# Layer 1 dense PEER: gates of the first token tile scattered into a zeroed DRAM table, in place of one-hot matmuls

A Trainium2 kernel in Tile, reviewed for correctness before it was run.

## The reference

~~~python
import jax, jax.numpy as jnp
from jax import lax
import numpy as np
D_MODEL = 1024
BATCH = 1
SEQ = 512
DEPTH = 2
DEC_BATCH = 8
DEC_SEQ = 16
PAST_LEN = 512
CHUNK = 64
N_EVEN = (DEPTH + 1) // 2
N_ODD = DEPTH // 2
RMS_EPS = 1e-6
CONV_DIM = D_MODEL // 2
CONV_WIDTH = 3
N_Q_HEADS = 8
N_KV_HEADS = 2
HEAD_DIM = 64
GQA_GROUP = N_Q_HEADS // N_KV_HEADS
ATTN_DIM = N_Q_HEADS * HEAD_DIM
KV_DIM = N_KV_HEADS * HEAD_DIM
WINDOW = 128
WINDOW_CHUNKS = WINDOW // CHUNK
BAND_KEYS = (WINDOW_CHUNKS + 1) * CHUNK
EVEN_SPLITS = [CONV_DIM, 2 * CONV_DIM, 3 * CONV_DIM, 3 * CONV_DIM + ATTN_DIM, 3 * CONV_DIM + ATTN_DIM + KV_DIM]
EVEN_IN_DIM = 3 * CONV_DIM + ATTN_DIM + 2 * KV_DIM
EVEN_MIX_DIM = CONV_DIM + ATTN_DIM
HGRN_EXPAND = 128
HGRN_HEADS = D_MODEL // HGRN_EXPAND
HGRN_DK = HGRN_EXPAND
HGRN_DV = D_MODEL // HGRN_HEADS
HGRN_BLOCK = 16
PEER_HEADS = 8
PEER_NKEYS = 128
PEER_N_EXPERTS = PEER_NKEYS * PEER_NKEYS
PEER_DKEY = 256
PEER_HALF = PEER_DKEY // 2
PEER_TOPK = 16
PEER_TOKEN_BLOCK = 128
kernel_name = 'hybrid_streaming_conv_swa_hgrn2_peer_step'
def rmsnorm(x, g):
    xf = x.astype(jnp.float32)
    y = xf * lax.rsqrt(jnp.mean(xf * xf, axis=-1, keepdims=True) + RMS_EPS)
    return (y * g.astype(jnp.float32)).astype(x.dtype)
def short_conv(u, buf, w):
    t = u.shape[1]
    up = jnp.concatenate([buf.astype(u.dtype), u], axis=1)
    y = w[0] * up[:, 0:t]
    for j in range(1, CONV_WIDTH):
        y = y + w[j] * up[:, j:j + t]
    return y, up[:, -(CONV_WIDTH - 1):]
def sink_attend(s, v, sinks, eq):
    sk = sinks.astype(jnp.float32).reshape(N_KV_HEADS, GQA_GROUP, 1, 1)
    m = jnp.maximum(jnp.max(s, axis=-1, keepdims=True), sk)
    p = jnp.exp(s - m)
    p = p / (jnp.sum(p, axis=-1, keepdims=True) + jnp.exp(sk - m))
    return jnp.einsum(eq, p.astype(v.dtype), v)
def swa_prompt(q, k, v, sinks):
    b, t = q.shape[:2]
    nc = t // CHUNK
    qc = q.reshape(b, nc, CHUNK, N_KV_HEADS, GQA_GROUP, HEAD_DIM)
    def band(z):
        zc = z.reshape(b, nc, CHUNK, N_KV_HEADS, HEAD_DIM)
        zp = jnp.pad(zc, ((0, 0), (WINDOW_CHUNKS, 0), (0, 0), (0, 0), (0, 0)))
        return jnp.concatenate([zp[:, j:j + nc] for j in range(WINDOW_CHUNKS + 1)], axis=2)
    kb, vb = band(k), band(v)
    key_chunk = jnp.arange(nc)[:, None] + (jnp.arange(BAND_KEYS) // CHUNK)[None, :] - WINDOW_CHUNKS
    valid = key_chunk >= 0
    s = jnp.einsum('bcqkgd,bcskd->bckgqs', qc, kb, preferred_element_type=jnp.float32) * (HEAD_DIM ** -0.5)
    s = jnp.where(valid[None, :, None, None, None, :], s, -jnp.inf)
    o = sink_attend(s, vb, sinks, 'bckgqs,bcskd->bcqkgd')
    return o.reshape(b, t, ATTN_DIM)
def swa_sample(q, k, v, k_cache, v_cache, sinks):
    b, t = q.shape[:2]
    kk = jnp.concatenate([k_cache.astype(k.dtype), k], axis=1)
    vv = jnp.concatenate([v_cache.astype(v.dtype), v], axis=1)
    qg = q.reshape(b, t, N_KV_HEADS, GQA_GROUP, HEAD_DIM)
    s = jnp.einsum('bqkgd,bskd->bkgqs', qg, kk, preferred_element_type=jnp.float32) * (HEAD_DIM ** -0.5)
    o = sink_attend(s, vv, sinks, 'bkgqs,bskd->bqkgd')
    return o.reshape(b, t, ATTN_DIM), kk[:, -WINDOW:], vv[:, -WINDOW:]
def even_mixer(xn, conv_buf, k_cache, v_cache, w_in, w_conv, q_gain, k_gain, sinks, w_out):
    b, t, _ = xn.shape
    z = xn @ w_in
    bg, cg, h, q, k, v = jnp.split(z, EVEN_SPLITS, axis=-1)
    conv_out, new_conv = short_conv(cg * h, conv_buf, w_conv)
    a_out = bg * conv_out
    q = rmsnorm(q.reshape(b, t, N_Q_HEADS, HEAD_DIM), q_gain)
    k = rmsnorm(k.reshape(b, t, N_KV_HEADS, HEAD_DIM), k_gain)
    v = v.reshape(b, t, N_KV_HEADS, HEAD_DIM)
    if k_cache is None:
        o = swa_prompt(q, k, v, sinks)
        new_k, new_v = k[:, -WINDOW:], v[:, -WINDOW:]
    else:
        o, new_k, new_v = swa_sample(q, k, v, k_cache, v_cache, sinks)
    mix = jnp.concatenate([a_out, o], axis=-1) @ w_out
    return mix, new_conv, new_k, new_v
def gla_blocks(q, k, v, logf, s0):
    b, t = q.shape[:2]
    L = HGRN_BLOCK
    n = -(-t // L)
    pad = n * L - t
    def blocks(z):
        zp = jnp.pad(z, ((0, 0), (0, pad), (0, 0), (0, 0)))
        return zp.reshape(b, n, L, z.shape[2], z.shape[3]).transpose(1, 0, 3, 2, 4)
    qb, kb, vb, fb = blocks(q), blocks(k), blocks(v), blocks(logf)
    causal = jnp.tril(jnp.ones((L, L), dtype=bool))
    def step(S, blk):
        qi, ki, vi, fi = blk
        cum = lax.cumsum(fi, axis=2)
        q_t = qi * jnp.exp(cum)
        k_t = ki * jnp.exp(-cum)
        A = jnp.where(causal, jnp.einsum('bhtd,bhsd->bhts', q_t, k_t), 0.0)
        o = jnp.einsum('bhts,bhse->bhte', A, vi) + jnp.einsum('bhtd,bhde->bhte', q_t, S)
        last = cum[:, :, -1:, :]
        S_new = jnp.exp(last[:, :, 0, :])[..., None] * S + jnp.einsum('bhsd,bhse->bhde', ki * jnp.exp(last - cum), vi)
        return S_new, o
    S, ob = lax.scan(step, s0, (qb, kb, vb, fb))
    o = ob.transpose(1, 0, 3, 2, 4).reshape(b, n * L, q.shape[2], v.shape[3])[:, :t]
    return o, S
def hgrn2_mixer(xn, state, w_in, lb_logits, layer, out_gain, w_out):
    b, t, _ = xn.shape
    z = xn @ w_in
    q, f, i, g = jnp.split(z, 4, axis=-1)
    lbs = jax.nn.softmax(lb_logits.astype(jnp.float32), axis=0)
    lbs = jnp.cumsum(lbs, axis=0) - lbs[0]
    lb = lbs[layer]
    fg = lb + (1.0 - lb) * jax.nn.sigmoid(f.astype(jnp.float32))
    logf = jnp.log(fg).reshape(b, t, HGRN_HEADS, HGRN_DK)
    kk = (1.0 - fg).reshape(b, t, HGRN_HEADS, HGRN_DK)
    qq = q.astype(jnp.float32).reshape(b, t, HGRN_HEADS, HGRN_DK)
    vv = i.astype(jnp.float32).reshape(b, t, HGRN_HEADS, HGRN_DV)
    o, S = gla_blocks(qq, kk, vv, logf, state.astype(jnp.float32))
    o = rmsnorm(o.reshape(b, t, D_MODEL).astype(xn.dtype), out_gain) * jax.nn.silu(g)
    return o @ w_out, S.astype(state.dtype)
def peer_ffn(xn, w_query, sub_keys, u_tab, v_tab):
    shape = xn.shape
    xf = xn.reshape(-1, D_MODEL)
    n = xf.shape[0]
    TB = PEER_TOKEN_BLOCK
    nb = -(-n // TB)
    xp = jnp.pad(xf, ((0, nb * TB - n), (0, 0))).reshape(nb, TB, D_MODEL)
    keys = sub_keys.astype(jnp.float32)
    def one_block(xb):
        q = (xb @ w_query).astype(jnp.float32).reshape(TB, PEER_HEADS, 2, PEER_HALF)
        s = jnp.einsum('thpd,hpkd->thpk', q, keys)
        sv, si = lax.top_k(s, PEER_TOPK)
        cand = sv[:, :, 0, :, None] + sv[:, :, 1, None, :]
        cand_idx = si[:, :, 0, :, None] * PEER_NKEYS + si[:, :, 1, None, :]
        cv, ci = lax.top_k(cand.reshape(TB, PEER_HEADS, PEER_TOPK * PEER_TOPK), PEER_TOPK)
        idx = jnp.take_along_axis(cand_idx.reshape(TB, PEER_HEADS, PEER_TOPK * PEER_TOPK), ci, axis=-1)
        gate = jax.nn.softmax(cv, axis=-1)
        u = jnp.take(u_tab, idx, axis=0)
        act = jax.nn.gelu(jnp.einsum('thkd,td->thk', u, xb).astype(jnp.float32), approximate=False)
        vr = jnp.take(v_tab, idx, axis=0)
        return jnp.einsum('thk,thkd->td', (gate * act).astype(xb.dtype), vr)
    y = lax.map(one_block, xp)
    return y.reshape(nb * TB, D_MODEL)[:n].reshape(shape)
def setup_inputs(seed: int = 0) -> dict:
    key = jax.random.key(seed)
    ks = jax.random.split(key, 22)
    f32 = jnp.float32
    def nrm(k, shape, scale):
        return scale * jax.random.normal(k, shape, f32)
    def gain(k, shape):
        return 1.0 + 0.01 * jax.random.normal(k, shape, f32)
    return {
        'x_prompt': nrm(ks[0], (BATCH, SEQ, D_MODEL), 1.0),
        'x_sample': nrm(ks[1], (DEC_BATCH, DEC_SEQ, D_MODEL), 1.0),
        'cache_conv': nrm(ks[2], (N_EVEN, DEC_BATCH, CONV_WIDTH - 1, CONV_DIM), 0.5),
        'cache_k': nrm(ks[3], (N_EVEN, DEC_BATCH, WINDOW, N_KV_HEADS, HEAD_DIM), 1.0),
        'cache_v': nrm(ks[4], (N_EVEN, DEC_BATCH, WINDOW, N_KV_HEADS, HEAD_DIM), 1.0),
        'state_hgrn': nrm(ks[5], (N_ODD, DEC_BATCH, HGRN_HEADS, HGRN_DK, HGRN_DV), 0.5),
        'norm_mix': gain(ks[6], (DEPTH, D_MODEL)),
        'norm_ffn': gain(ks[7], (DEPTH, D_MODEL)),
        'even_w_in': nrm(ks[8], (N_EVEN, D_MODEL, EVEN_IN_DIM), D_MODEL ** -0.5),
        'even_conv_w': nrm(ks[9], (N_EVEN, CONV_WIDTH, CONV_DIM), CONV_WIDTH ** -0.5),
        'even_q_gain': gain(ks[10], (N_EVEN, HEAD_DIM)),
        'even_k_gain': gain(ks[11], (N_EVEN, HEAD_DIM)),
        'even_sinks': nrm(ks[12], (N_EVEN, N_Q_HEADS), 0.5),
        'even_w_out': nrm(ks[13], (N_EVEN, EVEN_MIX_DIM, D_MODEL), EVEN_MIX_DIM ** -0.5),
        'hgrn_w_in': nrm(ks[14], (N_ODD, D_MODEL, 4 * D_MODEL), D_MODEL ** -0.5),
        'hgrn_lb': nrm(ks[15], (DEPTH, D_MODEL), 0.1),
        'hgrn_out_gain': gain(ks[16], (N_ODD, D_MODEL)),
        'hgrn_w_out': nrm(ks[17], (N_ODD, D_MODEL, D_MODEL), D_MODEL ** -0.5),
        'peer_w_query': nrm(ks[18], (DEPTH, D_MODEL, PEER_HEADS * PEER_DKEY), D_MODEL ** -0.5),
        'peer_sub_keys': nrm(ks[19], (DEPTH, PEER_HEADS, 2, PEER_NKEYS, PEER_HALF), PEER_HALF ** -0.5),
        'peer_u': nrm(ks[20], (DEPTH, PEER_N_EXPERTS, D_MODEL), D_MODEL ** -0.5),
        'peer_v': nrm(ks[21], (DEPTH, PEER_N_EXPERTS, D_MODEL), (PEER_HEADS * PEER_TOPK) ** -0.5),
    }
def reference(x_prompt, x_sample, cache_conv, cache_k, cache_v, state_hgrn, norm_mix, norm_ffn,
              even_w_in, even_conv_w, even_q_gain, even_k_gain, even_sinks, even_w_out,
              hgrn_w_in, hgrn_lb, hgrn_out_gain, hgrn_w_out,
              peer_w_query, peer_sub_keys, peer_u, peer_v):
    def run(x, conv_in, k_in, v_in, s_in):
        new_conv, new_k, new_v, new_s = [], [], [], []
        for l in range(DEPTH):
            j = l // 2
            xn = rmsnorm(x, norm_mix[l])
            if l % 2 == 0:
                mix, cb, kb, vb = even_mixer(
                    xn, conv_in[j], None if k_in is None else k_in[j], None if v_in is None else v_in[j],
                    even_w_in[j], even_conv_w[j], even_q_gain[j], even_k_gain[j], even_sinks[j], even_w_out[j])
                new_conv.append(cb)
                new_k.append(kb)
                new_v.append(vb)
            else:
                mix, sb = hgrn2_mixer(xn, s_in[j], hgrn_w_in[j], hgrn_lb, l, hgrn_out_gain[j], hgrn_w_out[j])
                new_s.append(sb)
            x = x + mix
            x = x + peer_ffn(rmsnorm(x, norm_ffn[l]), peer_w_query[l], peer_sub_keys[l], peer_u[l], peer_v[l])
        return x, jnp.stack(new_conv), jnp.stack(new_k), jnp.stack(new_v), jnp.stack(new_s)
    bp = x_prompt.shape[0]
    conv0 = jnp.zeros((N_EVEN, bp, CONV_WIDTH - 1, CONV_DIM), x_prompt.dtype)
    s0 = jnp.zeros((N_ODD, bp, HGRN_HEADS, HGRN_DK, HGRN_DV), x_prompt.dtype)
    y_prompt, conv_p, k_p, v_p, s_p = run(x_prompt, conv0, None, None, s0)
    y_sample, conv_s, k_s, v_s, s_s = run(x_sample, cache_conv, cache_k, cache_v, state_hgrn)
    return (y_prompt, y_sample, conv_p, k_p, v_p, s_p, conv_s, k_s, v_s, s_s)
_drawn_inputs = setup_inputs
def setup_inputs(seed=0):
    import zlib
    import numpy as np
    out = dict(_drawn_inputs(seed))
    spreads = {}
    factors = {'norm_mix': 3.361,
     'norm_ffn': 64.0,
     'even_q_gain': 38.638,
     'even_k_gain': 26.379,
     'even_sinks': 8.0,
     'hgrn_out_gain': 64.0}
    for name, (base, spread) in spreads.items():
        noise = np.random.default_rng([zlib.crc32(name.encode()), seed]).standard_normal(out[name].shape)
        drawn = base * np.exp(spread * noise) if base else spread * noise
        out[name] = __import__('jax').numpy.asarray(drawn.astype(out[name].dtype))
    for name, factor in factors.items():
        out[name] = (out[name] * factor).astype(out[name].dtype)
    return out
~~~

## The kernel before

This version passed the check below.

Parts that the change does not touch are left out, as marked.

~~~python
from contextlib import ExitStack
import concourse.bass as bass
import concourse.tile as tile
from concourse import mybir
from concourse._compat import with_exitstack
from concourse.masks import make_identity
F32 = mybir.dt.float32
F32R = mybir.dt.float32r
I32 = mybir.dt.int32
U32 = mybir.dt.uint32
U16 = mybir.dt.uint16
AF = mybir.ActivationFunctionType
OP = mybir.AluOpType
AX = mybir.AxisListType
EPS = 1e-6
NEG = -1e30
LOW = -3e38
NG = 6
NZ = 3
PACE = ((4,4,4,0)*10+(4,)*90,(3,))
THR = (1, 1, 1)
GM, GR, GS = ((4,),(1,)*40+(2,)*60), (8,8), (8,8)
KT = (1, 0)
LATER = 1000
ORDER = ('SSPSPSPSPSPPPPPPPPSPSPPPSPSPSPSS','SPPP'*50)
K0, SN = 56, (1,)
PS = 1000
SW2 = [('g', 'g', 'g')]
SB2 = ['s']
SW1, S1T = ('u4', 'uh', 'xa'), ('lay', 'lays', 'lay')
SHARE = (3, 3)
FR = (0, 1)
MK = 1
WB = dict(p=['y0','y1'],r=['y2','y3','s','y5'],o=['y4'])
KB = (0, 40)
LD = (1000, 0)
PO = (0, 1)
PEO = (0, 1)
LG = 4
DEEP = (54, 126)
LW = (1000, 1000)
RS = 0
SUM = dict(s=(None, "xn"), t=("vm", "vm"))
KQ = (-1, -1)
FE = ((12, 5, 72), (12, 5, 82))
class Group:
    def __init__(self, name, x, c0, n, tiles):
        self.name, self.x, self.c0, self.n, self.tiles = name, x, c0, n, tiles
    def xk(self, k):
        return self.x[:, k, self.c0:self.c0 + self.n]
@with_exitstack
def kernel_body(ctx: ExitStack, tc: tile.TileContext, t: dict):
    nc = tc.nc
    V, S, P, T, Y = nc.vector, nc.scalar, nc.gpsimd, nc.tensor, nc.sync
    con = ctx.enter_context(tc.tile_pool(name="con", bufs=1))
    sb = ctx.enter_context(tc.tile_pool(name="sb", bufs=1))
    ps = ctx.enter_context(tc.tile_pool(name="ps", bufs=1, space=bass.MemoryType.PSUM))
    dr = ctx.enter_context(tc.tile_pool(name="dr", bufs=1, space=bass.MemoryType.DRAM))
    BUFS = {"u4": 2, "uh": 2, "lo": 2, "v4": 4, "vh": 2, "w3": 2, "ge": 2, "g8": 2,
            "nat": 2, "g": NG, "sq": 2, "at": 2, "ai": 5, "vm": 1, "bt": 2, "bi": 2, "el": 2, "els": 2, "ln": 1,
            "gatea": 2, "mr": 1, "xa": 2, "xb": 4}
    def tl(tag, shape, dt=F32, name=None):
        return sb.tile(shape, dt, name=name or tag, tag=tag, bufs=BUFS.get(tag, 1))
    banks, turn = {}, {}
    def bank(tag):
        return ps.tile([128, 512], F32, name="p" + tag, tag=tag, bufs=1)
    def gps(who):
        turn[who] = turn.get(who, -1) + 1
        return bank(banks[who][turn[who] % len(banks[who])])
    cons = con.tile([128, 78], F32, name="cons")
    Y.dma_start(cons, t["cons"])
    gain = [cons[:, 8 * i:8 * i + 8] for i in range(4)]
    convw = cons[:, 32:44].rearrange("p (j c) -> p j c", c=4)
    og = cons[:, 46:54]
    lbl = cons[:, 54:70].rearrange("p (l c) -> p l c", c=8)
    sinks = cons[:, 70:78]
    xs = con.tile([128, 8, 128], F32, name="xs")
    Y.dma_start(xs, t["xT"][:, :, 512:640])
    xp = con.tile([128, 8, 512], F32, name="xp")
    Y.dma_start(xp, t["xT"][:, :, 0:512])
    GP = Group("p", xp, 0, 512, [(128 * i, "p", i) for i in range(4)])
    GS_ = Group("s", xs, 0, 128, [(0, "s", 0)])
    GT = Group("t", xp, 0, 128, [(0, "p", 0)])
    GA = Group("a", xp, 128, 384, [(128 * i, "p", i + 1) for i in range(3)])
    ident = con.tile([128, 128], F32, name="ident")
    make_identity(nc, ident)
    identr = con.tile([128, 128], F32R, name="identr")
    V.tensor_copy(identr, ident)
    ones = con.tile([128, 128], F32, name="ones")
    V.memset(ones, 1.0)
    ones2 = con.tile([128, 128], F32, name="ones2")
# ... lines 92 to 94 left out
    iota = con.tile([128, 128], F32, name="iota")
    P.iota(iota, pattern=[[1, 128]], base=0, channel_multiplier=0, allow_small_or_imprecise_dtypes=True)
    iota16 = iota[:, 0:16]
    qgain8 = con.tile([128, 1], F32, name="qgain8")
    V.tensor_scalar(qgain8, cons[:, 44:45], 0.125, None, op0=OP.mult)
    kgain = cons[:, 45:46]
    blk = con.tile([128, 128], F32, name="blk")
    P.memset(blk, 1.0)
    bview = blk.rearrange("p (b i) -> p b i", i=16)
    P.affine_select(bview, bview, pattern=[[-16, 8], [0, 16]], compare_op=OP.is_ge, fill=0.0,
                    base=0, channel_multiplier=1)
    P.affine_select(bview, bview, pattern=[[16, 8], [0, 16]], compare_op=OP.is_ge, fill=0.0,
                    base=15, channel_multiplier=-1)
    trib = con.tile([128, 128], F32, name="trib")
    P.affine_select(trib, blk, pattern=[[1, 128]], compare_op=OP.is_ge, fill=0.0,
                    base=0, channel_multiplier=-1)
    pblk = con.tile([128, 8], F32, name="pblk")
    V.tensor_reduce(pblk, bview, axis=AX.X, op=OP.add)
    V.tensor_scalar(pblk, pblk, 1.0 / 16, None, op0=OP.mult)
    par = con.tile([128, 2], F32, name="par")
    V.tensor_reduce(par, pblk.rearrange("p (g e) -> p e g", e=2), axis=AX.X, op=OP.add)
    scanm = con.tile([128, 512], F32, name="scanm")
    V.memset(scanm, 1.0)
    V.memset(scanm[:, 0:512:16], 0.0)
    lbt = con.tile([128, 6, 8], F32, name="lbt")
    V.tensor_tensor(lbt[:, 0], lbl[:, 0], lbl[:, 1], op=OP.max)
    for l in range(2):
        V.tensor_tensor(lbt[:, 1 + l], lbl[:, l], lbt[:, 0], op=OP.subtract)
    S.activation(lbt[:, 1:3], lbt[:, 1:3], AF.Exp)
    V.tensor_tensor(lbt[:, 3], lbt[:, 1], lbt[:, 2], op=OP.add)
    V.reciprocal(lbt[:, 3], lbt[:, 3])
    V.tensor_tensor(lbt[:, 1], lbt[:, 1], lbt[:, 3], op=OP.mult)
    V.tensor_tensor(lbt[:, 2], lbt[:, 2], lbt[:, 3], op=OP.mult)
    V.tensor_tensor(lbt[:, 4], lbt[:, 1], lbt[:, 2], op=OP.add)
    V.tensor_tensor(lbt[:, 4], lbt[:, 4], lbt[:, 1], op=OP.subtract)
    V.tensor_scalar(lbt[:, 5], lbt[:, 4], -1.0, 1.0, op0=OP.mult, op1=OP.add)
    lb, oml = lbt[:, 4], lbt[:, 5]
    zring = []
    for i in range(NZ):
        z = con.tile([128, 2, 63], F32, name=f"zr{i}")
        V.memset(z, 0.0)
        zring.append(z)
    lay = tl("lay", [128, 1536])
    lays = tl("lays", [128, 512])
    kTz = {"p": [lay[:, 512 * g:512 * g + 512] for g in range(2)], "s": [lays[:, 128 * g:128 * g + 128] for g in range(2)]}
    vnat = {"p": lay[:, 1024:1536].rearrange("p (s d) -> p s d", s=4), "s": lays[:, None, 256:384]}
    mask_s = lays[:, 384:512]
    for z in kTz.values():
        V.memset(z[0][64:128], 0.0)
        V.memset(z[1][0:64], 0.0)
    V.tensor_scalar(mask_s, blk, 1.0, -NEG, op0=OP.subtract, op1=OP.mult)
    Y.dma_start(t["o_ks"][:, 0:112, :], t["ck"][:, 16:128, :])
    Y.dma_start(t["o_vs"][:, 0:112, :], t["cv"][:, 16:128, :])
    marks = []
    def follow(ins, m):
        tc.add_manual_dep(ins.ins, m.ins.name, mybir.DependencyInfo(
            mybir.DependencyClass.NoSync, mybir.DependencyReason.SCHED_ONLY), reason="order")
    tg = {"s": dict(w=[('g', 'uh', 'lo')], sq="g", r="g", v="g", a="g", x="g"),
          "p": dict(w=("u4", "uh", "lo"), sq="sq", r="pa", v="pb", a="w3", x="ge")}
    def small(tag, n, name=None):
        return tl(tag, [128, 512 if n > 128 or tag != "idf" else 128], name=name)[:, :n]
    def rsqrt(who, src, n, inv, out):
        vn = small(tg[who]["v"], n, "rs_v")
        a = small(tg[who]["a"], n, "rs_a")
        V.tensor_scalar(vn, src, -0.5 * inv, -0.5 * EPS, op0=OP.mult, op1=OP.add)
        if RS:
            V.reciprocal(a, vn)
            S.activation(out, a, AF.Sqrt, scale=-0.5)
        else:
            S.activation(a, vn, AF.Ln, scale=-2.0)
            S.activation(out, a, AF.Exp, scale=-0.5)
        S.activation(a, out, AF.Square)
        V.tensor_tensor(a, a, vn, op=OP.mult)
        V.scalar_tensor_tensor(out, a, 1.5, out, op0=OP.add, op1=OP.mult)
    def split(hi, lo, src):
        S.activation(hi, src, AF.Copy)
# ... lines 171 to 193 left out
    def halves(tags, shape, src):
# ... lines 195 to 199 left out
        if tags[0] == "u4":
            mark[0] = d
        marks.append(d)
        return hi, lo
    def product2(p, w, xhl, first=None):
        for xv, wv in ((0, 0), (1, 0), (0, 1)):
            for k in range(8):
                m = T.matmul(p, w[wv][:, k], xhl(xv, k), start=(k == 0 and xv == wv), stop=(k == 7 and wv == 1))
                if first is not None:
                    follow(m, first)
                    first = None
    def product(p, w, xhl):
# ... lines 212 to 243 left out
    def out_proj(G, hl, w, r=None):
        if G is GP:
            for d in range(8):
                p = linear(hl, w[d])
                if r is not None:
                    pr = small(tg["p"]["sq"], 512, "pr")
                    V.tensor_tensor(pr, p, r, op=OP.mult)
                    p = pr
                V.tensor_tensor(G.xk(d), G.xk(d), p, op=OP.add)
                yield 1
        else:
            for h in range(2):
                q = linear4(hl, w[4 * h:4 * h + 4])
                if r is not None:
                    pr = small(tg["s"]["x"], 512, "pr").rearrange("p (b c) -> p b c", b=4)
                    V.tensor_tensor(pr, q, r[:, None].to_broadcast([128, 4, 128]), op=OP.mult)
                    q = pr
                xv = G.x[:, 4 * h:4 * h + 4]
                V.tensor_tensor(xv, xv, q, op=OP.add)
                yield 1
    def qk_norm(who, raw, n):
        sq = small(tg[who]["sq"], n, "qsq")
        S.activation(sq, raw, AF.Square)
        q2 = gps(who)[:, :n]
        T.matmul(q2, ones2, sq, start=True, stop=True)
        r = small(tg[who]["r"], n, "qr")
        rsqrt(who, q2, n, 1.0 / 64, r)
# ... lines 271 to 275 left out
    def conv(o, u, c):
        V.tensor_scalar(o, u[0], convw[:, 0, c:c + 1], None, op0=OP.mult)
        for j in (1, 2):
            V.scalar_tensor_tensor(o, u[j], convw[:, j, c:c + 1], o, op0=OP.mult, op1=OP.add)
    def even_p(mixt):
        w0 = t["w0"]
# ... lines 282 to 324 left out
    def even_s(mixt):
# ... lines 326 to 333 left out
        yield 1
        rows = linear4(xhl, w0[16:18], 2, keep=True)
        S.activation(vnat["s"][:, 0], rows[:, 128:256], AF.Copy)
        k = turned(rows, 1)[:, 0]
# ... lines 338 to 378 left out
    def attention(G, c0, kind, i, qT, mix):
# ... lines 380 to 388 left out
        for g in range(2):
            rows = slice(64 * g, 64 * g + 64)
            if kind == "s":
                pc = gps(who).rearrange("p (j b i) -> p j b i", j=4, b=8)
                for b in range(8):
                    T.matmul(pc[:, :, b], ckT[rows, b], qT[rows, :, c0 + 16 * b:c0 + 16 * b + 16],
                             start=True, stop=True)
                sT = tl("vm", [128, 4, 128], name="sT")
                S.activation(sT, pc.rearrange("p j b i -> p j (b i)"), AF.Copy)
            for j2 in range(2):
                sp = gps(who).rearrange("p (h k) -> p h k", h=2)
                for u in range(2):
                    j = 2 * j2 + u
                    q = qT[:, j, cols]
                    if kind == "s":
                        T.transpose(sp[:, u, 0:128], sT[:, j], ident)
                        T.matmul(sp[:, u, 128:256], q, kTz[who][g], start=True, stop=True)
                    else:
                        T.matmul(sp[:, u, 256 - w:256], q, kTz[who][g][:, 128 * i + 128 - w:128 * i + 128],
                                 start=True, stop=True)
                js = slice(2 * j2, 2 * j2 + 2)
                if kind == "s":
# ... lines 411 to 488 left out
    def hgrn(G, gs):
# ... lines 490 to 503 left out
        def lins(u):
# ... lines 505 to 519 left out
            yield (kt, kd, qt, vi, el)
        def gate(u):
            p = lin(3, u)
            S.activation(gs[:, u] if isp else gs[:, 4 * u:4 * u + 4].rearrange("p h t -> p (h t)"), p, AF.Silu)
# ... lines 524 to 625 left out
        for u in range(nu + 1):
# ... lines 627 to 637 left out
            if u and not isp:
                late.append(states(u - 1, units[-1]))
            if u < nu:
                units.append(unit)
        mix = lambda k: gs[:, k]
        if isp:
# ... lines 644 to 647 left out
        p = gps(G.name)[:, :G.n]
        T.matmul(p, ones, acc, start=True, stop=True)
        r = tl("gates", [128, 128], name="on_r") if not isp else tl("g8", [128, 512], name="on_r")
        rsqrt(G.name, p, G.n, 1.0 / 1024, r)
        yield from out_proj(G, hl, t["wo1"], r)
    def best(sv, si, w):
        V.max(out=sv[:, 0:8], in_=w)
        V.max_index(out=si[:, 0:8], in_max=sv[:, 0:8], in_values=w)
        m = tl("mr", [128, 128])[:, :w.shape[-1]]
        V.match_replace(out=m, in_to_replace=sv[:, 0:8], in_values=w, imm_value=LOW)
        V.max(out=sv[:, 8:16], in_=m)
        V.max_index(out=si[:, 8:16], in_max=sv[:, 8:16], in_values=m)
    def route_p(l, xhl, sv, si):
        for hp in range(16):
            if hp % 8 == 0:
                kt = tl("v4", [128, 8, 128], name="keys")
                Y.dma_start(kt, t["keys"][l, :, hp:hp + 8])
            q = small("ge", 512, "qq")
            S.activation(q, linear(xhl, t["wq"][l, hp]), AF.Copy)
            s = gps("p")
            for a in range(4):
                T.matmul(s[:, 128 * a:128 * a + 128], q[:, 128 * a:128 * a + 128], kt[:, hp % 8], start=True, stop=True)
            for a in range(4):
                best(sv[:, a, hp], si[:, a, hp], s[:, 128 * a:128 * a + 128])
            yield 1
    def route_s(l, xhl, sv, si, kt_tag):
        for m in range(4):
            if m % 2 == 0:
# ... lines 676 to 680 left out
            for a in range(4):
                T.matmul(s[:, 128 * a:128 * a + 128], q[:, 128 * a:128 * a + 128], kt[:, (4 * m + a) % 8],
                         start=True, stop=True)
            for a in range(4):
                best(sv[:, 4 * m + a], si[:, 4 * m + a], s[:, 128 * a:128 * a + 128])
            yield 1
    def select(name, sv, si, quad):
        cv = tl("cv", [128, 8, 16])
        ci = tl("ci", [128, 8, 16], U32)
        kf = tl("pb", [128, 2, 8, 16], name="kf")
        s5 = sv.rearrange("p (h s) k -> p h s k", s=2)
        i5 = si.rearrange("p (h s) k -> p h s k", s=2)
        cand = tl(quad, [128, 8, 112], name="cand")
        V.tensor_tensor(cand[:, :, 0:64].rearrange("p h (i j) -> p h i j", i=4),
                        s5[:, :, 0, 0:4, None].to_broadcast([128, 8, 4, 16]),
                        s5[:, :, 1, None, :].to_broadcast([128, 8, 4, 16]), op=OP.add)
        V.tensor_tensor(cand[:, :, 64:112].rearrange("p h (i j) -> p h i j", i=12),
                        s5[:, :, 0, 4:16, None].to_broadcast([128, 8, 12, 4]),
                        s5[:, :, 1, None, 0:4].to_broadcast([128, 8, 12, 4]), op=OP.add)
        for g in range(8):
            best(cv[:, g], ci[:, g], cand[:, g])
# ... lines 702 to 708 left out
        V.scalar_tensor_tensor(iu[:, 2], cf, 64.0, iu[:, 2], op0=OP.is_lt, op1=OP.mult)
        V.tensor_tensor(iu[:, 1], iu[:, 1], iu[:, 2], op=OP.add)
        for side in range(2):
            for hh in range(2):
                hs = slice(4 * hh, 4 * hh + 4)
                oh = tl(quad, [128, 64, 16], name="oh")
                V.tensor_tensor(oh, iu[:, side, 64 * hh:64 * hh + 64, None].to_broadcast([128, 64, 16]),
                                iota16[:, None, :].to_broadcast([128, 64, 16]), op=OP.is_equal)
                o4 = oh.rearrange("p (h k) i -> p h k i", h=4)
                V.tensor_tensor(o4, o4, i5[:, hs, side, None, :].to_broadcast([128, 4, 16, 16]), op=OP.mult)
                V.tensor_reduce(kf[:, side, hs].rearrange("p h k -> p (h k)"), oh, axis=AX.X, op=OP.add)
        gate = tl("gate" + name, [128, 8, 16])
        V.tensor_tensor(gate, cv, cv[:, :, 0:1].to_broadcast([128, 8, 16]), op=OP.subtract)
        S.activation(gate, gate, AF.Exp)
        gsum = tl("gsum", [128, 8])
        V.tensor_reduce(gsum, gate, axis=AX.X, op=OP.add)
        V.reciprocal(gsum, gsum)
        V.tensor_tensor(gate, gate, gsum[:, :, None].to_broadcast([128, 8, 16]), op=OP.mult)
        k2 = kf.rearrange("p s h k -> p s (h k)")
        return k2[:, 0], k2[:, 1], gate.rearrange("p h k -> p (h k)")
    def sparse_peer(G, l, xhl, sv, si, quad, acc=None):
        who = G.name
        xn = tl("xn", [128, 1024], name="xnn")
        for hf in range(2):
# ... lines 733 to 736 left out
            S.activation(xn[:, 512 * hf:512 * hf + 512], p, AF.Copy)
        k1, k2, gate = select(who, sv, si, quad)
        idf = tl("idf", [128, 128])
        V.scalar_tensor_tensor(idf, k1, 128.0, k2, op0=OP.mult, op1=OP.add)
        idt = None
        if acc is None:
            tp = gps(who)[:, :128]
            T.transpose(tp, idf, ident)
            idt = tl("bt", [128, 128], I32, name="idt")
            V.tensor_copy(idt, tp)
        yield 1
        idx = tl("bi", [128, 128], I32, name="idx")
        after(V.tensor_copy(idx, idf))
        w = tl("wact", [128, 128])
        rows = []
        for s in range(128 + LG):
            if s < 128:
                rows.append(tl("g", [128, 1024], name="gu"))
                P.indirect_dma_start(out=rows[s], out_offset=None, in_=t["u"][l],
                                     in_offset=bass.IndirectOffsetOnAxis(ap=idx[:, s:s + 1], axis=0))
            if s >= LG:
                g = rows[s - LG]
                d = V.tensor_tensor_reduce(out=g, in0=g, in1=xn, scale=1.0, scalar=0.0, op0=OP.mult, op1=OP.add,
                                           accum_out=w[:, s - LG:s - LG + 1])
                if paced[0] == 2:
# ... lines 762 to 765 left out
        S.activation(w, w, AF.Gelu)
        V.tensor_tensor(w, w, gate, op=OP.mult)
        if acc is not None:
            yield from weighted(G, l, idx, w, acc)
        else:
            yield from multiplied(G, l, idt, w)
    def put(G, l, hf, t0, n, q):
        xv = G.x[:, 4 * hf:4 * hf + 4, G.c0 + t0:G.c0 + t0 + n]
        V.tensor_tensor(xv, xv, q, op=OP.add)
        if l and t0 + n == 128:
            o0 = 512 if G is GS_ else G.c0
            Y.dma_start(t["o_y"][:, 4 * hf:4 * hf + 4, o0:o0 + 128], G.x[:, 4 * hf:4 * hf + 4, G.c0:G.c0 + 128])
    def weighted(G, l, idx, w, acc):
        y = tl(acc, [128, 1024], name="yv")
        rows = []
        for s in range(128 + LG):
            if s < 128:
                rows.append(tl("g", [128, 1024], name="gv"))
                P.indirect_dma_start(out=rows[s], out_offset=None, in_=t["v"][l],
                                     in_offset=bass.IndirectOffsetOnAxis(ap=idx[:, s:s + 1], axis=0))
            if s >= LG:
                e = s - LG
                if e == 0:
                    d = V.tensor_scalar(y, rows[e], w[:, e:e + 1], None, op0=OP.mult)
                else:
                    d = V.scalar_tensor_tensor(y, rows[e], w[:, e:e + 1], y, op0=OP.mult, op1=OP.add)
                if paced[0] == 2:
                    after(d, 4 - s % 4)
# ... lines 794 to 801 left out
    def multiplied(G, l, idt, w):
# ... lines 803 to 808 left out
        for s in range(128 + LG):
            if s < 128:
                rows.append(tl("g", [128, 1024], name="gv"))
                P.indirect_dma_start(out=rows[s], out_offset=None, in_=t["v"][l],
                                     in_offset=bass.IndirectOffsetOnAxis(ap=idt[:, tok[s]:tok[s] + 1], axis=0))
            yield 1
            if s < LG:
# ... lines 816 to 827 left out
            for hf in range(2):
                q0 = 64 * hf + 32 * c
                T.matmul(y[q0:q0 + 32], z[:, c, 31 - j:63 - j], rows[s - LG][:, 512 * hf:512 * hf + 512], start=(j == 0),
                         stop=(j == 31), skip_group_check=True, tile_position=(0, q0))
            if j < 31 or c == 0:
                continue
# ... lines 834 to 840 left out
    def dense_peer(l, xhl, sv, si):
        G = GA
        n = G.n
        FIRST, EACH, NA = FE[l]
        AHEAD = list(range(128 - NA, 128))
        nt = len(G.tiles)
        gd = dr.tile([n // 32, 128, 128, 32], F32, name="gd", tag="gd", bufs=1)
        sd = dr.tile([len(AHEAD), 128, n], F32, name="sd", tag="sd", bufs=1)
        early = iter(AHEAD)
        def ahead(m):
            for _ in range(m):
                k = next(early, None)
                if k is None:
                    return
# ... lines 855 to 860 left out
                Y.dma_start(sd[i], ge)
        def found(a, k1, k2, gate):
            tr = []
            for v, sc in ((k1, 1.0), (k2, 1.0), (gate, 1.0), (k1, -1.0), (gate, -2.0)):
                if sc > 0:
                    tp = gps("a")[:, :128]
                    T.transpose(tp, v, ident)
                d = tl("ai", [128, 128], name="tr")
                S.activation(d, tp if sc > 0 else tr[0 if v is k1 else 2], AF.Copy, scale=sc)
                tr.append(d)
            k1T, k2T, gT, nk1, ng = tr
            if FR[l]:
                gh = tl("sq", [128, 512], F32R, name="gh")
                split(gh[:, 0:128], ng, gT)
            for q in range(4):
                st = [tl("g8", [128, 64, 32], name=f"st{i}") for i in range(2)]
                for q2 in range(4):
                    t0 = 32 * q + 8 * q2
                    oh = tl("vm" if FR[l] else "vh", [128, 8, 128], name="ohb")
                    V.tensor_tensor(oh, iota[:, None, :].to_broadcast([128, 8, 128]),
                                    k2T[:, t0:t0 + 8, None].to_broadcast([128, 8, 128]), op=OP.is_equal)
                    if FR[l]:
                        e1 = tl("nat", [128, 8, 128], F32R, name="e1")
                        V.tensor_tensor(e1, iota[:, None, :].to_broadcast([128, 8, 128]),
                                        k1T[:, t0:t0 + 8, None].to_broadcast([128, 8, 128]), op=OP.is_equal)
                        ohh = tl("vh", [128, 8, 128], F32R, name="ohh")
                        V.tensor_tensor(ohh, oh, gh[:, t0:t0 + 8, None].bitcast(F32).to_broadcast([128, 8, 128]), op=OP.mult)
                    for t4 in range(2):
                        p = gps("a").rearrange("p (t k) -> p t k", t=4)
                        ats = tl("at", [128, 4, 128], F32R if FR[l] else F32, name="oha")
                        for u in range(4):
                            tt = t0 + 4 * t4 + u
                            at = ats[:, u]
                            if FR[l]:
                                o = 4 * t4 + u
                                S.activation(at, oh[:, o], AF.Copy, scale=ng[:, tt:tt + 1])
                                T.matmul(p[:, u], ohh[:, o], e1[:, o], start=True, stop=False)
                                T.matmul(p[:, u], at, e1[:, o], start=False, stop=True)
                                continue
                            if u % SHARE[l] == SHARE[l] - 1:
                                S.activation(at, iota, AF.Abs, bias=nk1[:, tt:tt + 1])
                                S.activation(at, at, AF.Relu, bias=gT[:, tt:tt + 1], scale=ng[:, tt:tt + 1])
                            else:
                                V.tensor_scalar(at, iota, k1T[:, tt:tt + 1], gT[:, tt:tt + 1],
                                                op0=OP.is_equal, op1=OP.mult)
                            T.matmul(p[:, u], oh[:, 4 * t4 + u], at, start=True, stop=True)
                        o0 = 8 * q2 + 4 * t4
                        for i in range(2):
                            S.activation(st[i][:, :, o0:o0 + 4].rearrange("p k t -> p t k"),
                                         p[:, :, 64 * i:64 * i + 64], AF.Copy)
                for i in range(2):
                    Y.dma_start(gd[4 * a + q, :, 64 * i:64 * i + 64, :], st[i])
                yield 1
        for _ in range(FIRST):
            ahead(1)
            yield 1
        for a in range(nt):
            for _ in found(a, *select("a", sv[:, a], si[:, a], "v4")):
                ahead(EACH)
                yield 1
        ahead(len(AHEAD))
        yp = [[bank(f"y{2 * a + hf}") for hf in range(2)] for a in range(nt)]
        gch = {}
        mult = [None, None]
        def scores(k):
            deep = DEEP[l] > k
            ge = small(("ge", "sq")[k % 2] if deep else "ge", n)
            if k in AHEAD:
                Y.dma_start(ge, sd[AHEAD.index(k)])
            else:
                w = halves(("u4", "uh", "lo"), [128, 8, 128], t["uT"][l, k])
                s = bank("b" if k < KB[l] and k % 2 else "s")[:, :n]
                product2(s, w, xhl, mult[1] if PEO[l] else None) if PO[l] else product(s, w, xhl)
                S.activation(ge, s, AF.Gelu)
            if k % 4 == 0:
                gch[k // 4] = tl("g8", [128, n // 32, 4, 32], name="gch")
                Y.dma_start(gch[k // 4], gd[:, :, k:k + 4, :].rearrange("g p k t -> p g k t"))
            g3 = ge.rearrange("p (g t) -> p g t", t=32)
            marks.append(None)
            marks[-1] = mult[0] = V.tensor_tensor(g3, g3, gch[k // 4][:, :, k % 4], op=OP.mult)
            wt = tl(("w3", "nat")[k % 2] if deep else "w3", [128, 2, 384], F32R, name="wt")[:, :, :n]
            marks.append(split(wt[:, 0], wt[:, 1], ge))
            return wt
        def values(k):
            return halves(("v4", "vh", "lo"), [128, 1024], t["v"][l][128 * k:128 * k + 128])
        def combine(k, wt, vh):
            for wv, vv in ((0, 0), (1, 0), (0, 1)):
                for a in range(nt):
                    for hf in range(2):
                        mult[1] = T.matmul(yp[a][hf], wt[:, wv, 128 * a:128 * a + 128], vh[vv][:, 512 * hf:512 * hf + 512],
                                 start=(k == 0 and wv == 0 and vv == 0), stop=(k == 127 and vv == 1))
        todo = iter(range(128))
        wts, vhs = {}, {}
        for k in range(128):
            while len(wts) <= (2 if DEEP[l] > k + 2 else 1):
                j = next(todo, None)
                if j is None:
                    break
                wts[j] = scores(j)
                if DEEP[l] <= j + 1 and j not in vhs:
                    vhs[j] = values(j)
            for j in (k, k + 1):
                if j < 128 and j not in vhs:
                    vhs[j] = values(j)
            combine(k, wts.pop(k), vhs[k])
            mark[0] = mult[0]
            yield 1
        for a, (c0, kind, i) in enumerate(G.tiles):
            for hf in range(2):
                ys = tl("vh", [128, 512], name="ys")
# ... lines 971 to 974 left out
                xv = G.x[:, 4 * hf:4 * hf + 4, G.c0 + c0:G.c0 + c0 + 128]
                V.tensor_tensor(xv, xv, q, op=OP.add)
                if l:
                    Y.dma_start(t["o_y"][:, 4 * hf:4 * hf + 4, G.c0 + c0:G.c0 + c0 + 128], xv)
    mark, paced = [None], [False]
    def after(ins, back=0):
        m = marks[-back] if back and len(marks) >= back else mark[0]
        if m is not None:
            tc.add_manual_dep(ins.ins, m.ins.name, mybir.DependencyInfo(
                mybir.DependencyClass.NoSync, mybir.DependencyReason.SCHED_ONLY), reason="order")
    gathers, late, later = [], [], [LATER]
    def gather(n):
        for _ in range(n):
            at = tc.cur_priority
            tc.cur_priority = at + later[0]
            while gathers:
                try:
                    next(gathers[0])
                    break
                except StopIteration:
                    gathers.pop(0)
            tc.cur_priority = at
    def chain_s(l):
        if l == 0:
            yield from even_s(None)
        else:
            yield from hgrn(GS_, tl("xc", [128, 8, 128], name="gss"))
        xhl = rmsnorm(GS_, 1 + 2 * l)
        tags = S1T if l else ("g", "g", "g")
        top = tl(tags[1], [128, 384], name="tops")
        sv = top[:, 0:256].rearrange("p (h k) -> p h k", k=16)
        si = top[:, 256:384].bitcast(U16).rearrange("p (h k) -> p h k", k=16)
        yield from route_s(l, xhl, sv, si, tags[0])
        sp = sparse_peer(GS_, l, xhl, sv, si, tags[2], SUM["s"][l])
        next(sp)
        gathers.append(sp)
        yield 1
    def mixer_p(l):
        if l == 0:
            mixt = [tl("v4", [128, 2, 512], name=f"mix{i}") for i in range(4)]
            yield from even_p(mixt)
        else:
            yield from hgrn(GP, GsP([tl("v4", [128, 2, 512], name=f"gs{i}") for i in range(4)]))
    class GsP:
        def __init__(self, w):
            self.w = w
        def __getitem__(self, key):
            return self.w[key[1] // 2][:, key[1] % 2]
    banks.update({"s": ["b", "y5"], "p": ["y0", "y1", "y2", "y3", "y4", "s"], "v": ["b"], "t": ["y4"]})
    cs = chain_s(0)
    for l in range(2):
        if l:
            tg["p"].update(sq="w3", r="ge", v="ge", a="g8")
            banks.update(WB)
        order = iter(ORDER[l])
        mp = mixer_p(l)
        mk, mark[0], paced[0] = 0, None, THR[0]
        later[0] = LW[l]
        while True:
            w = next(order, "P")
            if w == "S":
                if cs is not None:
                    next(cs, None)
                continue
            if next(mp, None) is None:
                break
            if gathers:
                gather(GM[l][mk % len(GM[l])])
                mk += 1
                if l and mk == PS:
                    banks["p"] = ["y0", "y1", "s"]
        for _ in cs or ():
            pass
        paced[0] = False
        later[0] = LATER
        xhl = rmsnorm(GP, 1 + 2 * l)
        banks.update({"p": ["y0", "y1", "y2", "y3"], "a": ["y0", "y1", "y2", "y3"], "h": ["s", "y5"]})
        sv, si = tl("v4", [128, 4, 16, 16], name="sv"), tl("w3", [128, 4, 16, 16], U16, name="si")
        xa = lambda v, k, xhl=xhl: xhl(v, k)[:, 128:512]
        xt = lambda v, k, xhl=xhl: xhl(v, k)[:, 0:128]
        de = dense_peer(l, xa, sv[:, 1:4], si[:, 1:4])
        for i, _ in enumerate(route_p(l, xhl, sv, si)):
            if i < FE[l][0]:
                next(de)
            gather(GR[l])
        spt = sparse_peer(GT, l, xt, sv[:, 0], si[:, 0], "v4", SUM["t"][l])
        next(spt)
        if KT[l] < 0:
            gathers.append(spt)
        for i in range(12):
            next(de)
            if i == KQ[l]:
                gathers.append(spt)
            gather(GS[l])
        mark[0], paced[0] = None, THR[1 + l]
        marks.clear()
        later[0] = LD[l]
        if l == 0:
            banks.update({"s": ["s"], "u": ['b']})
            tg["s"] = dict(w=[SW1], sq="sq", r="pa", v="pb", a="idf", x="pa")
            cs = chain_s(1)
        for k, _ in enumerate(de):
            if k == KT[l]:
                gathers.append(spt)
            if l or gathers and (gathers[0] is spt or cs is not None):
                gather(PACE[l][k % len(PACE[l])])
            if l == 0 and cs is not None and k >= K0:
                if spt not in gathers:
                    tg["s"]["w"] = SW2
                    banks["s"] = SB2
                    if late and next(late[0], None) is None:
                        late.pop(0)
                for _ in range(SN[k % len(SN)]):
                    if cs is not None and next(cs, None) is None:
                        cs = None
        if l == 0:
            while late:
                for _ in late.pop(0):
                    pass
            for _ in cs or ():
                pass
            cs = None
        paced[0] = False
# ... lines 1098 to 1100 left out
def kernel(**inputs):
# ... lines 1102 to 1105 left out
    C = np.ascontiguousarray
# ... lines 1107 to 1117 left out
    cons = np.concatenate(
        [col(a["norm_mix"][0]), col(a["norm_ffn"][0]), col(a["norm_mix"][1]), col(a["norm_ffn"][1]),
         a["even_conv_w"][0].reshape(3, 4, 128).transpose(2, 0, 1).reshape(128, 12),
         np.tile(a["even_q_gain"][0], 2)[:, None], np.tile(a["even_k_gain"][0], 2)[:, None],
         col(a["hgrn_out_gain"][0]),
         a["hgrn_lb"].reshape(2, 8, 128).transpose(2, 0, 1).reshape(128, 16),
         np.broadcast_to(a["even_sinks"][0], (128, 8))], 1)
    ins = {
        "xT": C(xall.T.reshape(8, 128, 640).transpose(1, 0, 2)),
        "cons": C(cons),
# ... lines 1128 to 1138 left out
    }
    ins["uT"] = C(np.stack([blocks(u.T) for u in a["peer_u"]]))
    for l in range(2):
        ins[f"u{l}"] = C(a["peer_u"][l])
        ins[f"v{l}"] = C(a["peer_v"][l])
    outs = {
        "o_y": (128, 8, 640), "o_cp": (128, 4, 2), "o_kp": (128, 128), "o_vp": (128, 128), "o_sp": (128, 8, 128),
# ... lines 1146 to 1149 left out
    for k, v in ins.items():
        t[k] = nc.dram_tensor(k, v.shape, mybir.dt.from_np(v.dtype), kind="ExternalInput").ap()
    for k, s in outs.items():
        t[k] = nc.dram_tensor(k, s, F32, kind="ExternalOutput").ap()
    t["u"] = [t["u0"], t["u1"]]
    t["v"] = [t["v0"], t["v1"]]
    with tile.TileContext(nc, schedule_with_timeline_sim=True) as tc:
        kernel_body(tc, t)
    r = run_bass_kernel_spmd(nc, [ins], core_ids=[0]).results[0]
    y = r["o_y"].transpose(1, 0, 2).reshape(1024, 640).T
    return (
# ... lines 1161 to 1172 left out
~~~

## The change

In layer 1 the dense PEER path built its gate matrix for all three token tiles with one-hot compares and matmuls in `found`. The change handles the first tile with indirect DMAs that add each gate straight into a DRAM table `gz`, which is cleared by four DMAs while the mixer runs. The scatters go out in eight batches of 16, with small Pool memsets as fences between them and before the table is read. The VectorE, TensorE and ScalarE time this saves is used to compute more expert blocks ahead in each step (`FE` goes from 5 to 8); the total stays 82.

~~~diff
--- before.py
+++ after.py
@@ -41,9 +41,10 @@
 LW = (1000, 1000)
 RS = 0
 SUM = dict(s=(None, "xn"), t=("vm", "vm"))
 KQ = (-1, -1)
-FE = ((12, 5, 72), (12, 5, 82))
+SC = (0, 1)
+FE = ((12, 5, 72), (12, 8, 82))
 class Group:
     def __init__(self, name, x, c0, n, tiles):
         self.name, self.x, self.c0, self.n, self.tiles = name, x, c0, n, tiles
     def xk(self, k):
@@ -128,8 +129,29 @@
     V.tensor_tensor(lbt[:, 4], lbt[:, 1], lbt[:, 2], op=OP.add)
     V.tensor_tensor(lbt[:, 4], lbt[:, 4], lbt[:, 1], op=OP.subtract)
     V.tensor_scalar(lbt[:, 5], lbt[:, 4], -1.0, 1.0, op0=OP.mult, op1=OP.add)
     lb, oml = lbt[:, 4], lbt[:, 5]
+    place = con.tile([128, 2], F32, name="place")
+    P.iota(place[:, 0:1], pattern=[[1, 1]], base=0, channel_multiplier=1, allow_small_or_imprecise_dtypes=True)
+    for g in range(3):
+        V.tensor_scalar(place[:, 1:2], place[:, 0:1], g * (32.0 * 128 * 128) + 32.0 * (g + 1), 32.0 * 128 * 128 - 32,
+                        op0=OP.is_ge, op1=OP.mult)
+        V.tensor_tensor(place[:, 0:1], place[:, 0:1], place[:, 1:2], op=OP.add)
+    gz = dr.tile([4, 128, 128, 32], F32, name="gz", tag="gz", bufs=1)
+    zero = con.tile([128, 256], F32, name="zero")
+    V.memset(zero, 0.0)
+    stone = con.tile([1, 1], F32, name="stone")
+    fills = []
+    def cleared():
+        flat = gz.rearrange("g p k t -> (g p k t)").rearrange("(p r c) -> p r c", p=128, c=256)
+        for i in range(0, 64, 16):
+            fills.append(Y.dma_start(flat[:, i:i + 16], zero[:, None].to_broadcast([128, 16, 256])))
+            for _ in range(6):
+                yield 1
+    def behind(ins, others):
+        for d in others:
+            tc.add_manual_dep(ins.ins, d.ins.name, mybir.DependencyInfo(
+                mybir.DependencyClass.Sync, mybir.DependencyReason.DATA), reason="gates in DRAM")
     zring = []
     for i in range(NZ):
         z = con.tile([128, 2, 63], F32, name=f"zr{i}")
         V.memset(z, 0.0)
@@ -910,12 +932,37 @@
                                          p[:, :, 64 * i:64 * i + 64], AF.Copy)
                 for i in range(2):
                     Y.dma_start(gd[4 * a + q, :, 64 * i:64 * i + 64, :], st[i])
                 yield 1
+        def spread(k1, k2, gate):
+            at = tl("ai", [128, 128], name="at0")
+            V.scalar_tensor_tensor(at, k2, 128.0, k1, op0=OP.mult, op1=OP.add)
+            V.tensor_scalar(at, at, 32.0, place[:, 0:1], op0=OP.mult, op1=OP.add)
+            ati = tl("ai", [128, 128], I32, name="ati")
+            V.tensor_copy(ati, at)
+            flat = gz.rearrange("g p k (t o) -> (g p k t) o", o=1)
+            last = fills
+            for h in range(9):
+                f = P.memset(stone, 0.0)
+                behind(f, last)
+                if fences:
+                    follow(f, fences[-1])
+                fences.append(f)
+                last = []
+                for j in range(16 * h, min(16 * h + 16, 128)):
+                    d = P.indirect_dma_start(out=flat, out_offset=bass.IndirectOffsetOnAxis(ap=ati[:, j:j + 1], axis=0),
+                                             in_=gate[:, j:j + 1], in_offset=None, compute_op=OP.add)
+                    tc.declare_no_dep(d.ins, group="gz", reason="other elements")
+                    tc.add_to_no_dep_group("gz", d.ins)
+                    follow(d, f)
+                    last.append(d)
+        fences = []
         for _ in range(FIRST):
             ahead(1)
             yield 1
-        for a in range(nt):
+        if SC[l]:
+            spread(*select("a", sv[:, 0], si[:, 0], "v4"))
+        for a in range(SC[l], nt):
             for _ in found(a, *select("a", sv[:, a], si[:, a], "v4")):
                 ahead(EACH)
                 yield 1
         ahead(len(AHEAD))
@@ -933,9 +980,12 @@
                 product2(s, w, xhl, mult[1] if PEO[l] else None) if PO[l] else product(s, w, xhl)
                 S.activation(ge, s, AF.Gelu)
             if k % 4 == 0:
                 gch[k // 4] = tl("g8", [128, n // 32, 4, 32], name="gch")
-                Y.dma_start(gch[k // 4], gd[:, :, k:k + 4, :].rearrange("g p k t -> p g k t"))
+                if SC[l]:
+                    behind(Y.dma_start(gch[k // 4][:, 0:4], gz[:, :, k:k + 4, :].rearrange("g p k t -> p g k t")), fences[-1:])
+                g0 = 4 * SC[l]
+                Y.dma_start(gch[k // 4][:, g0:], gd[g0:, :, k:k + 4, :].rearrange("g p k t -> p g k t"))
             g3 = ge.rearrange("p (g t) -> p g t", t=32)
             marks.append(None)
             marks[-1] = mult[0] = V.tensor_tensor(g3, g3, gch[k // 4][:, :, k % 4], op=OP.mult)
             wt = tl(("w3", "nat")[k % 2] if deep else "w3", [128, 2, 384], F32R, name="wt")[:, :, :n]
@@ -1026,13 +1076,15 @@
         if l:
             tg["p"].update(sq="w3", r="ge", v="ge", a="g8")
             banks.update(WB)
         order = iter(ORDER[l])
+        clears = cleared() if SC[l] else iter(())
         mp = mixer_p(l)
         mk, mark[0], paced[0] = 0, None, THR[0]
         later[0] = LW[l]
         while True:
             w = next(order, "P")
+            next(clears, None)
             if w == "S":
                 if cs is not None:
                     next(cs, None)
                 continue
@@ -1042,8 +1094,10 @@
                 gather(GM[l][mk % len(GM[l])])
                 mk += 1
                 if l and mk == PS:
                     banks["p"] = ["y0", "y1", "s"]
+        for _ in clears:
+            pass
         for _ in cs or ():
             pass
         paced[0] = False
         later[0] = LATER
@@ -1060,9 +1114,9 @@
         spt = sparse_peer(GT, l, xt, sv[:, 0], si[:, 0], "v4", SUM["t"][l])
         next(spt)
         if KT[l] < 0:
             gathers.append(spt)
-        for i in range(12):
+        for i in range(12 - 4 * SC[l]):
             next(de)
             if i == KQ[l]:
                 gathers.append(spt)
             gather(GS[l])
~~~

## The check

The check is the build for the chip, then a run in the instruction-level simulator with its race detector on. The run must end, and the outputs must be finite and agree with the reference within bounds. The ways it can end:

A. it passes
B. a data race: two accesses to the same memory (SBUF, PSUM or DRAM) that nothing orders, a PSUM bank conflict among them
C. a semaphore race: a wait that different increments can meet, or an increment or clear that is not ordered with a wait and can change what the wait sees
D. deadlock or hang: instructions wait on each other for ever, whether the build finds the cycle, the simulator stops, or the run times out
E. NaN or inf turns up in an output or on the way
F. wrong values: finite, but they differ from the reference by more than the check allows
G. a read of memory that was never written or still holds another tile's data, or an access out of bounds
H. the build refuses the kernel: no space, an operand or instruction that the hardware rules do not allow, or a check of the builder such as low-precision accumulation
I. the chip stops the program with an error

## The review, before the run

**Addresses in `gz` (highest risk).** The reader uses `gz[:, :, k:k + 4, :].rearrange("g p k t -> p g k t")`. Token p of the tile must therefore land at `g*524288 + (k2*128 + k1)*32 + t`, with g = p//32 and t = p%32. `spread` forms `(k2*128 + k1)*32 + place`, so `place` must equal p + 524256·g.

Running the `place` loop by hand, with step `32.0 * 128 * 128 - 32` = 524256:

- Trip g=0 has threshold 32. Tokens 32..127 become p + 524256, so token 32 is 524288, token 64 is 524320 and token 96 is 524352.
- Trip g=1 has threshold 524288 + 64 = 524352. Tokens 64..95 hold 524320..524351 and fail the test. Only tokens 96..127 pass, becoming 1048608..1048639.
- Trip g=2 has threshold 1048576 + 96 = 1048672. No token reaches it.

The first 32·g has already been subtracted by the earlier steps, so the threshold should be g·524288 + 32. The code writes `32.0 * (g + 1)`.

As a result, tokens 64..95 add their gates into group 1 at t+32, which is column k+1 of tokens 32..63. Tokens 96..127 land in group 2, also one k late, so they appear as gates of tokens 64..95. Group 3 stays zero.

Prompt tokens 160..255 are therefore wrong. Tokens 160..191 receive foreign gates, 192..223 receive another token's shifted gates, and 224..255 receive no PEER contribution. With `norm_ffn` scaled by 64, the PEER term is a large part of `o_y`, so this is far beyond rounding. All addresses stay below 2097152 and the table is fully zeroed, so nothing is out of bounds, unwritten or NaN.

**Ordering of `gz`.** The four fills cover 64 rows of 256 per partition: 128·64·256 = 2097152 elements, the whole table. The generator is drained by `for _ in clears: pass` before `dense_peer`. The first fence waits for the fills through `behind(f, last)`. Each later fence waits for the 16 scatters before it. The ninth, with an empty batch, covers the last 16. The loads wait for `fences[-1:]`. This chain is complete.

**Scatters in flight together.** Sixteen accumulating scatters have no dependency on one another, by `declare_no_dep`, justified as "other elements". The Trainium skill's "DMA: Bandwidth & Descriptors" says that overlapping accumulates to the same bytes lose additions, and that indices inside one scatter must be unique. With correct addresses that holds: a token's experts in one batch are distinct, and tokens differ in t or g.

With the wrong `place`, token 64+t at k1 and token 32+t at k1+1 share an element when k2 agrees. Assuming near-uniform indices, about 32·8·256/16384 = 4 such pairs fall in one batch. A race detector that resolves indirect addresses, or one that takes the whole table, could stop the run first.

**Semaphores and deadlock.** All edges point to earlier instructions. `ai` has five slots: `at0` frees after the copy, `ati` after the scatters, and the next `found` tiles can wait for both. No cycle is visible.

**Generator counts.** Layer 1 now has 12 + 2·4 yields, matched by `range(12 - 4 * SC[l])`. `ahead` produces 12 + 64 = 76 of 82 blocks, and the rest come from `ahead(len(AHEAD))`. Safe.

**`gd` and `gch`.** Tiles 1 and 2 write groups 4..11 and the load takes `gd[g0:]` with g0 = 4. The two loads fill all 12 groups of `gch`. Layer 0 keeps its old form. Safe.

**Numerics and dtypes.** Offsets stay below 2^21, exact in fp32, then become I32. The accumulate is issued from GpSimd, the queue that allows it. Safe.

**Space.** `zero`, `place` and `stone` add a little over 1 KiB per partition. The omitted lines prevent a full count, so a small refusal risk remains.

Least trust: the threshold `g * (32.0 * 128 * 128) + 32.0 * (g + 1)` in the `place` loop.

A 3%, B 16%, C 2%, D 2%, E 1%, F 68%, G 2%, H 5%, I 1%

Forecast: F.

## The result

The version failed with a data race.

~~~text
RaceCondition: Single-core race (core 0)
READ(gz_123) without proper synchronization with prior op WRITE(gz_123) that updates DMASW2_49 to 1568, but this READ only waited on DMASW2_49 >= 1552. Both are SDMA packets (numbered per (queue, engine) ring, over the whole run, in the order their producers registered them): prior is packet #778 on SWDGE queue 0 (qPoolDynamic) engine 7; current is packet #779 on SWDGE queue 0 (qPoolDynamic) engine 15: different SDMA engines of one queue, and nothing but a waited semaphore orders packets across engines. Remedy: wait the earlier DMA's semaphore before issuing the later one, or keep every packet [cut]
Prior Instruction I-23731 :  PL DMACopy wait:S[DMASW2_49]>=1552 out=[dt.float32@gz_123_set:[[1, 2097152], [1, 1]]] in=[dt.float32@gatea_23686_set+10:[[128, 128], [1, 1]], dt.int32@ati_23696_set+10:[[128, 128], [1, 1]], R[Pool_last_index_23729]] queue=qPoolDynamic mode=Copy oob_is_err=True cce_op=AluOpType.add single_packet=False ant_dge_precooked=False  update:S[DMASW2_49]+=16
Current Instruction I-23734 :  PL DMACopy wait:S[DMASW3_49]>=1552 out=[dt.float32@gz_123_set:[[1, 2097152], [1, 1]]] in=[dt.float32@gatea_23686_set+11:[[128, 128], [1, 1]], dt.int32@ati_23696_set+11:[[128, 128], [1, 1]], R[Pool_last_index_23732]] queue=qPoolDynamic mode=Copy oob_is_err=True cce_op=AluOpType.add single_packet=False ant_dge_precooked=False  update:S[DMASW3_49]+=16
~~~

## The repair

A later version passed the same check. Against the failing version:

~~~diff
--- before.py
+++ after.py
@@ -127,27 +127,29 @@
     V.tensor_tensor(lbt[:, 1], lbt[:, 1], lbt[:, 3], op=OP.mult)
     V.tensor_tensor(lbt[:, 2], lbt[:, 2], lbt[:, 3], op=OP.mult)
     V.tensor_tensor(lbt[:, 4], lbt[:, 1], lbt[:, 2], op=OP.add)
     V.tensor_tensor(lbt[:, 4], lbt[:, 4], lbt[:, 1], op=OP.subtract)
     V.tensor_scalar(lbt[:, 5], lbt[:, 4], -1.0, 1.0, op0=OP.mult, op1=OP.add)
     lb, oml = lbt[:, 4], lbt[:, 5]
     place = con.tile([128, 2], F32, name="place")
     P.iota(place[:, 0:1], pattern=[[1, 1]], base=0, channel_multiplier=1, allow_small_or_imprecise_dtypes=True)
     for g in range(3):
-        V.tensor_scalar(place[:, 1:2], place[:, 0:1], g * (32.0 * 128 * 128) + 32.0 * (g + 1), 32.0 * 128 * 128 - 32,
+        V.tensor_scalar(place[:, 1:2], place[:, 0:1], g * (32.0 * 128 * 128) + 32, 32.0 * 128 * 128 - 32,
                         op0=OP.is_ge, op1=OP.mult)
         V.tensor_tensor(place[:, 0:1], place[:, 0:1], place[:, 1:2], op=OP.add)
     gz = dr.tile([4, 128, 128, 32], F32, name="gz", tag="gz", bufs=1)
     zero = con.tile([128, 256], F32, name="zero")
-    V.memset(zero, 0.0)
     stone = con.tile([1, 1], F32, name="stone")
     fills = []
     def cleared():
+        while mark[0] is None:
+            yield 1
+        after(V.memset(zero, 0.0))
         flat = gz.rearrange("g p k t -> (g p k t)").rearrange("(p r c) -> p r c", p=128, c=256)
         for i in range(0, 64, 16):
             fills.append(Y.dma_start(flat[:, i:i + 16], zero[:, None].to_broadcast([128, 16, 256])))
             for _ in range(6):
                 yield 1
     def behind(ins, others):
         for d in others:
             tc.add_manual_dep(ins.ins, d.ins.name, mybir.DependencyInfo(
                 mybir.DependencyClass.Sync, mybir.DependencyReason.DATA), reason="gates in DRAM")
~~~

## Which parts matter

Each of these was run through the same check:

- only the part of the repair at lines 136 to 136 (from `V.tensor_scalar(place[:, 1:2], place[:, 0:1], g * (32.0 * 128 * 128) +`) of the failing version: passed the check
- only the part of the repair at lines 141 to 141 (from `V.memset(zero, 0.0)`) of the failing version: was refused by the build ("  line 1209, in kernel: with tile.TileContext(nc, schedule_with_timeline_sim=True) as tc:")
- only the part of the repair at lines 145 to 145 (from `flat = gz.rearrange("g p k t -> (g p k t)").rearrange("(p r c) -> p r `) of the failing version: failed with a data race, as before

## Why

**The fault.** Sixteen accumulating scatters of one batch go out with no dependency on one another. `declare_no_dep` removes their dependencies with the reason "other elements". That claim depends on `place`, and the `place` loop computes it wrongly:

`g * (32.0 * 128 * 128) + 32.0 * (g + 1), 32.0 * 128 * 128 - 32`

The layout needs place(p) = p + 524256·(p//32). Each passing step adds 524256, which already takes away 32, so the threshold should stay 32 above each group's base.

- Trip g=0, threshold 32: tokens 32..127 gain 524256. Token 32 is at 524288 and token 64 at 524320.
- Trip g=1, threshold 524352: tokens 64..95 hold 524320..524351 and fail. Tokens 96..127 pass and reach 1048608..1048639.
- Trip g=2, threshold 1048672: no token passes.

So token 64+t has place 524288+32+t, while token 32+t has 524288+t. Write e for k2·128+k1. The two tokens hit the same float of `gz` whenever e of token 32+t equals e+1 of token 64+t.

**How the message arises.** The operands `gatea_23686_set+10` and `+11` are columns j=10 and j=11. `spread` runs once, for layer 1, and both columns belong to its batch h=0 (j 0..15). The only fence before them is the one that opens the batch.

The scatter of column 10 raises `DMASW2_49` to 1568. The scatter of column 11 itself waits for `DMASW3_49` at 1552, and the detector finds it ordered only after `DMASW2_49 >= 1552`. By the inference given under Not settled, its accumulate reads an element that column 10 wrote, on another SDMA engine, with no wait on 1568.

The engine numbers fit. If the descriptor swizzle printed for 128-partition transfers also holds here, engine 7 carries partitions 28..31 and 60..63, and engine 15 carries 92..95 and 124..127. Tokens 60..63 and 92..95 are exactly a colliding pair of ranges. That mapping is not shown for these scatters.

**The repair.** The line that cures it replaces `32.0 * (g + 1)` by `32`. The thresholds become 32, 524320 and 1048608. Tokens 32, 64 and 96 then land on 524288, 1048576 and 1572864, the bases of groups 1, 2 and 3.

Tokens now own disjoint elements. A batch of 16 is one head, whose candidates are distinct (k1, k2) pairs, so "other elements" is true inside a batch. Different heads of one token may pick the same expert, and the fences order those. This is a cure: the scatters, `declare_no_dep` and the fences are unchanged, and run alone this line passed.

The other lines delay the clearing of `zero` and the fills until `mark[0]` is set. They have nothing to do with the race. Adding the later memset and wait alone left the race as before. Removing `V.memset(zero, 0.0)` alone was refused by the build, plausibly because `zero` is then never written; the printed text gives only a location.

**Not settled.** The run stopped at the race, so the wrong outputs that the misplaced gates should give were not run. The element and the tokens of the reported pair are not printed. The message prints the whole table as `out`. That the detector judges actual elements is inferred from the one-line run, which passed with the same declaration.

## On a chip

Yes, it would do harm. The Trainium skill's "DMA: Bandwidth & Descriptors" states that a trn2 accumulate reads its destination and writes it later with nothing holding the bytes, so one of two overlapping additions can be lost. By the arithmetic of the code, the gates of tokens 64..127 of the tile would also lie at other tokens' addresses even if no addition were lost; neither was run on a chip.

## The review in hindsight

The review named the cause, down to the threshold in the `place` loop, and chose another letter. It also traced the road to the race: "With the wrong `place`, token 64+t at k1 and token 32+t at k1+1 share an element when k2 agrees." It then gave B 16% and F 68%.

The step that went wrong was the order of failure. Outputs are compared after the run ends, while the race detector acts during it. The review wrote that a detector "that resolves indirect addresses, or one that takes the whole table, could stop the run first". Both kinds lead to B once an unordered pair overlaps. The run would go on to wrong values if the detector honoured `declare_no_dep`, which no line shown supported, or if no unordered pair overlapped, which the review's own count made unlikely. Having found a shared element inside a batch whose scatters carry no dependency on one another, it should have put B ahead of F.

Its count was also off. "32·8·256/16384 = 4 such pairs fall in one batch" multiplies by eight heads, but a batch of 16 columns is one head. The uniform estimate is 32·256/16384 = 0.5 per batch and 4 over all eight batches. That is still enough to expect a collision in the run.

## What to carry to other kernels

When a dependency is removed because accesses touch "other elements", the address arithmetic becomes the synchronization, so compute it at every group boundary. A staircase built by repeated compare-and-add must be traced with the values already updated by earlier steps. An address error that makes two unordered accumulates overlap can stop as a race before any output is compared.
